# Transformer trunk: chunked gated linear attention, gated feed-forward, spatial gating MLP

A Trainium2 kernel in raw Bass, and a series of changes to it. Each change is traced through the code, then its result is given.

The kernel programs each engine's queue by hand and orders the engines only with counting semaphores. Weights are staged and cut into high and low parts, and `product` issues three matmuls per contraction tile. The attention part walks `NC` chunks of 128 tokens: GpSimd writes decay exponents for seven `LEVELS` into the two slots of `ebuf`, the scalar engine exponentiates them in place, Vector multiplies them with `qk` into `zbuf`, and the tensor engine turns each level into scores that Vector merges into `att`. The sync engine reloads the chunk buffers `al_c`, `xc_hi`, `xc_lo`, `qk` and `v_sb` once their readers have counted themselves done. Many per-chunk thresholds are written as `of(c, per, k)`, meaning `c * per + k`.

## The inputs

The reference program's inputs, by name, type and shape:

~~~text
x: float32 [1, 1024, 1024]
norm_mix: float32 [2, 1024]
norm_ffn: float32 [2, 1024]
norm_final: float32 [1024]
w_ffn_gate: float32 [2, 1024, 2816]
w_ffn_up: float32 [2, 1024, 2816]
w_ffn_down: float32 [2, 2816, 1024]
a_w_in: float32 [1, 1024, 3088]
a_w_gate2: float32 [1, 16, 512]
a_b_gate: float32 [1, 512]
a_g_norm: float32 [1, 256]
a_w_out: float32 [1, 1024, 1024]
b_w_in: float32 [1, 1024, 6144]
b_b_in: float32 [1, 6144]
b_ln_g: float32 [1, 3072]
b_ln_b: float32 [1, 3072]
b_w_s: float32 [1, 8, 128, 128]
b_b_s: float32 [1, 8, 128]
b_w_out: float32 [1, 3072, 1024]
c_w_pw1: float32 [0, 1024, 2048]
c_b_pw1: float32 [0, 2048]
c_w_dw: float32 [0, 31, 1024]
c_b_dw: float32 [0, 1024]
c_ln_g: float32 [0, 1024]
c_ln_b: float32 [0, 1024]
c_w_pw2: float32 [0, 1024, 1024]
c_b_pw2: float32 [0, 1024]
d_w_in: float32 [0, 1024, 2608]
d_pe_k: float32 [0, 32, 64]
d_w_ck1: float32 [0, 2048, 256]
d_w_ck2: float32 [0, 256, 64]
d_pe_v: float32 [0, 32, 64]
d_w_cv1: float32 [0, 2048, 256]
d_w_cv2: float32 [0, 256, 64]
d_w_out: float32 [0, 1024, 1024]
~~~

## The kernel

This version passes the check below. Parts that the changes do not touch are left out, as marked.

~~~python
from contextlib import ExitStack
import numpy as np
import concourse.bass as bass
from concourse import mybir
F32 = mybir.dt.float32
FR = mybir.dt.float32r
U8 = mybir.dt.uint8
ALU = mybir.AluOpType
ACT = mybir.ActivationFunctionType
P = 128
EPS = 1e-6
BANK = 512
GLA_HEADS = 4
GLA_TAU = 16.0
STAGES = 4
LEVELS = [64, 32, 16, 8, 4, 2, 1]
class WeightBlocks:
    def __init__(self, phases):
        self.phase, self.slot, self.landed, self.before = {}, [], [], []
        value, last = [0] * STAGES, [0] * STAGES
        for name, iterations, dmas, slots in phases:
            self.phase[name] = (len(self.slot), len(dmas))
# ... lines 23 to 29 left out
    def at(self, name, i, b):
        first, per = self.phase[name]
        if isinstance(i, int):
            n = first + per * i + b
            return self.slot[n], self.landed[n], n + 1, self.before[n]
        n = first + per + b
        step = self.landed[n + per] - self.landed[n]
        return (self.slot[n], (i - 1) * step + self.landed[n], (i - 1) * per + (n + 1),
                (i - 1) * per + self.before[n])
def trunk_kernel(nc, x, norm_mix, norm_ffn, norm_final, w_ffn_gate, w_ffn_up, w_ffn_down,
# ... lines 40 to 42 left out
    _, S, D = x.shape
    F = w_ffn_gate.shape[2]
    KT = D // P
    TT = S // P
    HALVES = S // BANK
    H = GLA_HEADS
    DK, DV = D // (2 * H), D // H
    RANK = a_w_gate2.shape[1]
    o_k, o_v, o_g, o_a = H * DK, 2 * H * DK, 2 * H * DK + H * DV, 2 * H * DK + 2 * H * DV
    CH = P
    E = b_w_out.shape[1]
    G = b_w_s.shape[1]
    GC = E // G
    GE = GC // P
    FC = 256
    FT = FC // P
    FSTEPS = F // FC
# ... lines 60 to 62 left out
    qk_d = nc.dram_tensor("qk_scratch", (2 * H, P, S), F32).ap()
    v_d = nc.dram_tensor("v_scratch", (S, D), F32).ap()
    al_d = nc.dram_tensor("a_lr_scratch", (RANK, S), F32).ap()
    u_d = nc.dram_tensor("gmlp_v_scratch", (G, TT, P, GC), F32).ap()
# ... lines 67 to 73 left out
    with ExitStack() as top:
        def make(stack, name, shape, dt=F32):
            return stack.enter_context(nc.sbuf_tensor(name, shape, dt))
        def sb(name, shape, dt=F32):
            return make(top, name, shape, dt)
        def sem(name):
            return top.enter_context(nc.semaphore(name))
        ps = top.enter_context(nc.psum_tensor("ps", [P, 8, BANK], F32))
        RING = 6144
# ... lines 83 to 94 left out
        def ga(name, shape, dt=F32):
            return make(gla, name, shape, dt)
# ... lines 97 to 195 left out
        def wait(eng, s, value):
            if not isinstance(value, int) or value > 0:
                eng.wait_ge(s, value)
        def ring(main, more, at, n):
            return main[:, at:at + n] if at < RING else more[:, at - RING:at - RING + n]
        def w_hi(at, n):
            return ring(w_hi_main, w_hi_more, at, n)
        def w_lo(at, n):
            return ring(w_lo_main, w_lo_more, at, n)
        def f32(ap):
            return ap.bitcast(F32)
        def k4(ap):
            return ap.rearrange("p (k t) -> p k t", k=4)
        def tile(t):
            return slice(t * P, (t + 1) * P)
        def half(h):
            return slice(h * BANK, (h + 1) * BANK)
        def of(i, per, k):
            return i * per + k
        def at_gla(m, k):
            return (m % 2) * 8 * BANK + k * BANK
        def at_ffn(b):
            return b * BANK
        def at_gv(b):
            return b * GC
        def at_gp(b):
            return b * GC if b < 8 else 8 * GC + (b - 8) * BANK
        def src_gla(m, k):
            rows = slice(k * P, (k + 1) * P)
            col = [0, o_v, o_k, o_v + BANK, o_g, o_g + BANK][m] if m < 6 else (m - 6) * BANK
            return (a_w_in if m < 6 else a_w_out)[0, rows, col:col + BANK]
# ... lines 227 to 233 left out
        def src_gv(i, b):
            g = i * 2 + b // 8
            return [(0, GC, b_w_in[0, (b % 8) * P:(b % 8 + 1) * P, bass.ds(g * GC + E, GC)])]
        def src_gp(g, b):
            if b < 8:
                return [(0, GC, b_w_in[0, b * P:(b + 1) * P, bass.ds(g * GC, GC)])]
            kt, ch = (b - 8) // 2, (b - 8) % 2
            return [(0, BANK, b_w_out[0, bass.ds(g * GC + kt * P, P), half(ch)])]
# ... lines 242 to 257 left out
        def load_block(sp, name, i, b):
            slot, _, _, before = blocks.at(name, i, b)
            wait(sp, w_lo_done, before)
            for col, n, source in src(name, i, b):
                sp.dma_start(stage[:, slot, col:col + n], source).then_inc(staged[slot], 16)
        def gla_used(m):
            if m < 4:
                return proj_ready, 8 * (m + 1)
            return (g_ready, 2 * NC - 5 + m) if m < 6 else (ao_ready, TT * (m - 5))
        def cut_hi(act, name, i, b, used):
# ... lines 268 to 272 left out
            nc.scalar.activation(w_hi(at, n), stage[:, slot, 0:n], ACT.Copy).then_inc(w_hi_done, 1)
        def cut_lo(pool, name, i, b):
            slot, _, count, _ = blocks.at(name, i, b)
            at, n = place(name, b)
            wait(pool, w_hi_done, count)
            nc.gpsimd.tensor_tensor(w_lo(at, n), stage[:, slot, 0:n], f32(w_hi(at, n)),
                                    ALU.subtract).then_inc(w_lo_done, 1)
        def block_cut(pe, name, i, b):
            wait(pe, w_lo_done, blocks.at(name, i, b)[2])
        def product(pe, bank, s_hi, s_lo, m_hi_, m_lo_, k, last):
            pe.matmul(bank, s_hi, m_hi_, start=(k == 0), stop=False)
            pe.matmul(bank, s_hi, m_lo_, start=False, stop=False)
            return pe.matmul(bank, s_lo, m_hi_, start=False, stop=last)
# ... lines 286 to 298 left out
        def norm_turn(pe, n, t, slot):
            pe.wait_ge(normed[n], t + 1)
            wait(pe, x_lo_done[n], 2 * t)
            for k in range(KT):
                mm = pe.transpose(ps[:, 1 + 2 * (k // 4), tile(k % 4)], slot[:, tile(k)], ident[:, :])
                if k % 4 == 3:
                    mm.then_inc(turned[n], 1)
        def norm_hi(act, n, t):
            for b in range(2):
                act.wait_ge(turned[n], 2 * t + b + 1)
                nc.scalar.activation(x_hi[:, 4 * b:4 * b + 4, tile(t)], k4(ps[:, 1 + 2 * b, :]),
                                     ACT.Copy).then_inc(x_hi_done[n], 1)
        def norm_lo(dve, n, t):
            for b in range(2):
                dve.wait_ge(x_hi_done[n], 2 * t + b + 1)
                nc.vector.tensor_tensor(x_lo[:, 4 * b:4 * b + 4, tile(t)], k4(ps[:, 1 + 2 * b, :]),
                                        f32(x_hi[:, 4 * b:4 * b + 4, tile(t)]),
                                        ALU.subtract).then_inc(x_lo_done[n], 1)
        def level(ap, b):
            return ap.rearrange("p (m two b) -> p m two b", two=2, b=b)
        qk_flat = qk[:, :, :].rearrange("p h t -> p (h t)")
        q_all, k_all = qk_flat[:, 0:H * CH], qk_flat[:, H * CH:2 * H * CH]
        NL = len(LEVELS)
        NC = S // CH
        vb, vg, v_bias = vn[:, 0:2, :], vn[:, 2:6, :], vn[:, 6:8, :]
        def loop(eng, n, body):
            body(0, False)
            with eng.Fori(1, n - 1) as i:
                body(i, False)
            body(n - 1, True)
        block = top.enter_context(nc.Block())
        @block.sync
        def _(sp):
# ... lines 332 to 349 left out
            sp.dma_start(b_gate[:, :], a_b_gate).then_inc(const_ld, 16)
            def chunk_loads(col, which):
                cols = bass.ds(col, CH)
                if which == "al":
                    sp.dma_start(al_c[:, :], al_d[:, cols]).then_inc(al_ld, 16)
                elif which == "xc":
                    sp.dma_start(f32(xc_hi[:, :, :]), f32(x_hi[:, :, cols])).then_inc(xc_ld, 16)
                    sp.dma_start(f32(xc_lo[:, :, :]), f32(x_lo[:, :, cols])).then_inc(xc_ld, 16)
                elif which == "qk":
                    sp.dma_start(qk[:, :, :], qk_d[:, :, cols].rearrange("h p t -> p h t")).then_inc(qk_ld, 16)
                else:
                    sp.dma_start(v_sb[:, :], v_d[cols, :]).then_inc(v_ld, 16)
            for m in range(4):
# ... lines 363 to 365 left out
                if m == 3:
                    sp.wait_ge(turned[0], 2 * TT)
                    sp.wait_ge(x_lo_done[0], 2 * TT)
                    sp.wait_ge(al_stored, 16)
                    chunk_loads(0, "al")
                    chunk_loads(0, "xc")
                for j in range(8):
                    if j < 4:
# ... lines 374 to 379 left out
                    else:
                        sp.wait_ge(v_copied, 8 * (m // 2) + j + 1)
                        dst = v_d[tile(j), half(m // 2)]
                    sp.dma_start(dst, evac[:, q % 4, :]).then_inc(evac_stored[q % 4], 16)
                    if q == 25:
                        for s in range(4):
                            sp.wait_ge(evac_stored[s], 16 * 6)
                        chunk_loads(0, "qk")
            for s in range(4):
                sp.wait_ge(evac_stored[s], 16 * 8)
            chunk_loads(0, "v")
            for b in range(8):
                load_block(sp, "gla", 0, 40 + b)
            def at(value):
                return value if isinstance(value, int) else sp.snap(value)
            def move_y(c, col):
                sp.wait_ge(y_lo_done, of(c, 2, 2))
                cols = bass.ds(col, CH)
                sp.dma_start(f32(x_hi[:, :, cols]), f32(y_hi[:, :, :])).then_inc(y_moved, 16)
                sp.dma_start(f32(x_lo[:, :, cols]), f32(y_lo[:, :, :])).then_inc(y_moved, 16)
            def chunk(c, last):
                before, after = at((c - 1) * CH), at((c + 1) * CH)
                if not isinstance(c, int) or c > 0:
                    move_y(c - 1, before)
                if not last:
                    sp.wait_ge(g_ready, of(c, 2, 2))
                    if not isinstance(c, int) or c < NC - 2:
                        chunk_loads((c + 2) * CH, "al")
                    chunk_loads(after, "xc")
                    sp.wait_ge(qk_decayed, of(c, 2, 2))
                    sp.wait_ge(z_done, of(c, NL, NL))
                    sp.wait_ge(level_ready, of(c, NL + 1, 1))
                    chunk_loads(after, "qk")
                    sp.wait_ge(s_ready, of(c, 2, 2))
                    chunk_loads(after, "v")
            def residual(t):
                sp.dma_start(resid[:, t, :], x_d[t]).then_inc(xr_ld[t // 3 > 0], 16)
            sp.wait_ge(z_ready, 1)
            chunk_loads(CH, "al")
            chunk(0, False)
            with sp.Fori(1, NC - 2) as c:
                chunk(c, False)
            chunk(NC - 2, False)
            chunk(NC - 1, True)
            for b in range(48, 52):
                load_block(sp, "gla", 0, b)
            sp.wait_ge(g_ready, 2 * NC)
            residual(0)
            residual(1)
            sp.wait_ge(qk_decayed, 2 * NC - 1)
            sp.wait_ge(z_done, NL * NC)
            sp.wait_ge(level_ready, (NL + 1) * (NC - 1) + 1)
            residual(2)
            for b in range(52, 56):
                load_block(sp, "gla", 0, b)
            sp.wait_ge(o_ready, 2 * NC)
            for t in range(3, TT):
                residual(t)
            for b in range(56, 60):
                load_block(sp, "gla", 0, b)
            move_y(NC - 1, (NC - 1) * CH)
            for b in range(60, 64):
                load_block(sp, "gla", 0, b)
# ... lines 443 to 488 left out
            def group_loads(g):
                small_loads(g)
                v_loads(g)
# ... lines 492 to 530 left out
            for s in range(2):
                sp.wait_ge(out_stored[s], 16 * TT // 2)
        @block.gpsimd
        def _(pool):
            nc.gpsimd.memset(ones[:, :], 1.0).then_inc(consts_set, 1)
            nc.gpsimd.memset(eps_col[:, :], EPS).then_inc(consts_set, 1)
            for b in range(8):
                cut_lo(pool, "gla", 0, b)
            pool.wait_ge(wa_hi_done, 1)
            nc.gpsimd.tensor_tensor(wa_lo[:, :, :], wa_stage[:, :, :], f32(wa_hi[:, :, :]),
                                    ALU.subtract).then_inc(wa_lo_done, 1)
            for b in range(8, 40):
                cut_lo(pool, "gla", 0, b)
            def chunk(c, last):
                pool.wait_ge(bcum_done, c + 1)
                for n, b in enumerate(LEVELS):
                    bv, ev = level(bcum[:, :], b), level(ebuf[:, n % 2, :], b)
                    edge = bv[:, :, 0, b - 1:b].to_broadcast([P, H * CH // (2 * b), b])
                    wait(pool, z_done, of(c, NL, max(n - 1, 0)))
                    nc.gpsimd.tensor_tensor(ev[:, :, 1, :], bv[:, :, 1, :], edge, ALU.subtract)
                    nc.gpsimd.tensor_tensor(ev[:, :, 0, :], edge, bv[:, :, 0, :],
                                            ALU.subtract).then_inc(exponent_done, 1)
                    if n == 1 and isinstance(c, int) and c == 0:
                        for b5 in range(40, 48):
                            cut_lo(pool, "gla", 0, b5)
                pool.wait_ge(g_silu, of(c, 2, 2))
                gv_ = g_sb[:, :].rearrange("p (h e) -> p h e", h=H)
                for h in range(H):
                    gain = nc.gpsimd.tensor_tensor(gv_[:, h, :], gv_[:, h, :], gnorm_bc[:, :], ALU.mult)
                gain.then_inc(g_gained, 1)
                if last:
                    for b in range(48, 64):
                        cut_lo(pool, "gla", 0, b)
            pool.wait_ge(const_ld, 16 * 6)
            loop(pool, NC, chunk)
            for b in range(8):
                cut_lo(pool, "ffn0", 0, b)
            def ffn_cuts(layer, after):
                name = f"ffn{layer}"
                def step(i, last):
                    for b in range(8, 12):
                        cut_lo(pool, name, i, b)
                    for b in range(8):
                        if not last:
                            cut_lo(pool, name, i + 1, b)
                        elif after:
                            cut_lo(pool, after, 0, b)
                loop(pool, FSTEPS, step)
            ffn_cuts(0, "gv")
            def gv(i, last):
                for b in range(8, 16):
                    cut_lo(pool, "gv", i, b)
                for b in range(8):
                    if not last:
                        cut_lo(pool, "gv", i + 1, b)
                    else:
                        cut_lo(pool, "gp", 0, b)
            loop(pool, G // 2, gv)
            def scale_vn(g):
                pool.wait_ge(ln_ld, of(g, 32, 32))
                for t in range(TT):
                    pool.wait_ge(vn_centred, of(g, TT, t + 1))
                    nc.gpsimd.tensor_tensor(vn[:, t, :], vn[:, t, :], ln_g_bc[:, :], ALU.mult
                                            ).then_inc(vn_scaled, 1)
                    pool.wait_ge(vn_scaled, of(g, TT, t + 1))
                    nc.gpsimd.tensor_tensor(vn[:, t, :], vn[:, t, :], ln_b_bc[:, :], ALU.add
                                            ).then_inc(vn_done, 1)
            scale_vn(0)
            def gp(g, last):
                for b in range(8, 14):
                    cut_lo(pool, "gp", g, b)
                for b in range(8):
                    if not last:
                        cut_lo(pool, "gp", g + 1, b)
                    else:
                        cut_lo(pool, "ffn1", 0, b)
                if not last:
                    scale_vn(g + 1)
            loop(pool, G, gp)
            ffn_cuts(1, None)
        @block.scalar
        def _(act):
# ... lines 613 to 625 left out
            def exp_abs(c):
                act.wait_ge(z_ready, c + 1)
                wait(act, log_a_done, of(c, 1, 0))
                nc.scalar.activation(soft[:, :], ps[:, 2, :], ACT.Abs).then_inc(z_abs, 1)
                act.wait_ge(z_abs, c + 1)
                nc.scalar.activation(soft[:, :], soft[:, :], ACT.Exp, scale=-1.0).then_inc(z_exp, 1)
            def softplus(c):
                act.wait_ge(z_exp, c + 1)
                nc.scalar.activation(soft[:, :], soft[:, :], ACT.Ln, bias=1.0).then_inc(z_soft, 1)
            for m in range(4):
                for j in range(8):
# ... lines 637 to 639 left out
                    if m % 2 == 0:
# ... lines 641 to 643 left out
                        nc.scalar.activation(evac[:, q % 4, :], ps[:, 4 + q % 4, :], ACT.Copy).then_inc(qk_copied, 1)
                    if m == 1 and j == 0:
                        for h in range(HALVES):
                            act.wait_ge(al_ready, h + 1)
                            nc.scalar.activation(al_sb[:, half(h)], ps[0:RANK, 2 * h, :], ACT.Copy
                                                 ).then_inc(al_copied, 1)
            act.wait_ge(al_ld, 16)
            exp_abs(0)
            softplus(0)
            def turn_hi(c):
                wait(act, y_moved, of(c, 32, 0))
                for b in range(2):
                    act.wait_ge(y_turned, of(c, 2, b + 1))
                    nc.scalar.activation(y_hi[:, 4 * b:4 * b + 4, :], k4(ps[:, 6 + b, :]), ACT.Copy
                                         ).then_inc(y_hi_done, 1)
            def cumulated(c):
                act.wait_ge(cum_ready, c + 1)
                wait(act, exponent_done, of(c, NL, 0))
                nc.scalar.activation(bcum[:, :], ps[:, 3, :], ACT.Copy, scale=1.0 / GLA_TAU).then_inc(bcum_done, 1)
            def chunk(c, last):
                first = isinstance(c, int) and c == 0
                def expo(n):
                    act.wait_ge(exponent_done, of(c, NL, n + 1))
                    nc.scalar.activation(ebuf[:, n % 2, :], ebuf[:, n % 2, :], ACT.Exp).then_inc(exp_done, 1)
                expo(0)
                expo(1)
                if first:
                    for b in range(8):
                        cut_hi(act, "gla", 0, 40 + b, gla_used(3))
                act.wait_ge(bcum_done, c + 1)
                wait(act, o_ready, of(c, 2, 0))
                nc.scalar.activation(q_dec[:, :, :], bcum[:, :].rearrange("p (h t) -> p h t", h=H), ACT.Exp
                                     ).then_inc(q_exp, 1)
                if not last:
                    exp_abs(c + 1)
                expo(2)
                if not first:
                    turn_hi(c - 1)
                if not last:
                    softplus(c + 1)
                expo(3)
                if not last:
                    wait(act, k_turned, of(c, 1, 0))
                    for h in range(H):
                        nc.scalar.activation(k_dec[:, h, :], bcum[:, tile(h)], ACT.Exp, scale=-1.0,
                                             bias=bcum[:, h * CH + CH - 1:h * CH + CH]).then_inc(k_exp, 1)
                    wait(act, state_done, of(c, H, 2))
                    nc.scalar.activation(eb_last[:, :], bcum[:, CH - 1::CH], ACT.Exp).then_inc(last_exp, 1)
                expo(4)
                expo(5)
                expo(6)
                if not last:
                    cumulated(c + 1)
                wait(act, y_turned, of(c, 2, 0))
                for b in range(2):
                    act.wait_ge(g_ready, of(c, 2, b + 1))
                    nc.scalar.activation(g_sb[:, half(b)], ps[:, b, :], ACT.Silu).then_inc(g_silu, 1)
                if not last:
                    act.wait_ge(k_turned, c + 1)
                    wait(act, s_ready, of(c, 2, 0))
                    nc.scalar.activation(k_dec_t[:, :, :], k4(ps[:, 2, :]), ACT.Copy).then_inc(k_dec_t_done, 1)
                    act.wait_ge(log_a_done, c + 2)
                else:
                    for b in range(48, 56):
                        cut_hi(act, "gla", 0, b, gla_used(4))
                for h in range(H):
                    act.wait_ge(o_ready, of(c, 2, h // 2 + 1))
                    nc.scalar.activation(soft[:, 0:DV], ps[:, 6 + h // 2, (h % 2) * DV:(h % 2 + 1) * DV],
                                         ACT.Square, accum_out=ostat[:, 0, h:h + 1]).then_inc(o_sq, 1)
                    act.wait_ge(o_sq, of(c, H, h + 1))
                nc.scalar.activation(ostat[:, 1, :], ostat[:, 0, :], ACT.Sqrt, bias=eps_col[:, 0:1],
                                     scale=1.0 / DV).then_inc(o_root, 1)
            for s in range(4):
                act.wait_ge(evac_stored[s], 16 * 8)
            cumulated(0)
            loop(act, NC, chunk)
            turn_hi(NC - 1)
            for b in range(56, 64):
                cut_hi(act, "gla", 0, b, gla_used(5))
            for t in range(TT + 2):
# ... lines 724 to 730 left out
                if t >= 2:
                    norm_hi(act, 1, t - 2)
            def ffn_act(layer, n, after):
                s, name = fsem[layer], f"ffn{layer}"
                before = (go_ready, 16 * G) if layer else gla_used(7)
                def step(i, last):
                    for p in range(4):
# ... lines 738 to 742 left out
                        cut_hi(act, name, i, 8 + p,
                               before if isinstance(i, int) and i == 0 else (s["down_ready"], of(i, 16, 0)))
                        act.wait_ge(s["prod_done"], of(i, 4, p + 1))
                        nc.scalar.activation(h_hi[:, j, half(hf)], prod[:, p % 2, :], ACT.Copy
                                             ).then_inc(s["h_hi_done"], 1)
                    if not last:
                        for b in range(8):
                            cut_hi(act, name, i + 1, b, (s["up_ready"], of(i, 4, 4)))
                        return
                    for t in range(TT + (2 if after else 0)):
                        if t < TT:
                            act.wait_ge(s["down_added"], 16 * i + 2 * t + 2)
                            if after:
                                wait(act, turned[n], 2 * (t - 1))
                                if t < 4:
                                    cut_hi(act, after, 0, 2 * t, (s["up_ready"], of(i, 4, 4)))
                                    cut_hi(act, after, 0, 2 * t + 1, (s["up_ready"], of(i, 4, 4)))
                            else:
                                wait(act, out_stored[t % 2], 16 * (t // 2))
                            norm_square(act, n, t, resid[:, t, :], work[:, t % 2, :])
                        if after and t >= 2:
                            norm_hi(act, n, t - 2)
                loop(act, FSTEPS, step)
            ffn_act(0, 2, "gv")
            def gv(i, last):
                for par in range(2):
                    for t in range(TT):
# ... lines 770 to 775 left out
                        free = (gv_ready, of(i, 16, 8 * par))
                        if par == 0 and isinstance(i, int) and i == 0:
                            free = (fsem[0]["down_ready"], 16 * FSTEPS)
                        if par == 0:
# ... lines 780 to 820 left out
        def _(dve):
# ... lines 822 to 828 left out
            def log_sigmoid(c):
                dve.wait_ge(z_soft, c + 1)
                wait(dve, cum_ready, of(c, 1, 0))
                nc.vector.scalar_tensor_tensor(out=log_a[:, :], in0=ps[:, 2, :], scalar=0.0, in1=soft[:, :],
                                               op0=ALU.min, op1=ALU.subtract).then_inc(log_a_done, 1)
            def scale_q(c):
                dve.wait_ge(qk_ld, of(c, 16, 16))
                nc.vector.tensor_scalar(q_all, q_all, float(DK) ** -0.5, None, ALU.mult).then_inc(q_scaled, 1)
            for m in (1, 3):
                for j in range(8):
                    q = 8 * m + j
                    dve.wait_ge(proj_ready, q + 1)
                    dve.wait_ge(evac_stored[q % 4], 16 * (q // 4))
                    nc.vector.tensor_copy(evac[:, q % 4, :], ps[:, 4 + q % 4, :]).then_inc(v_copied, 1)
                    if m == 3 and j == 6:
                        log_sigmoid(0)
# ... lines 845 to 849 left out
            def turn_lo(c):
                for b in range(2):
                    dve.wait_ge(y_hi_done, of(c, 2, b + 1))
                    nc.vector.tensor_tensor(y_lo[:, 4 * b:4 * b + 4, :], k4(ps[:, 6 + b, :]),
                                            f32(y_hi[:, 4 * b:4 * b + 4, :]), ALU.subtract).then_inc(y_lo_done, 1)
            def chunk(c, last):
                first = isinstance(c, int) and c == 0
                dve.wait_ge(q_scaled, c + 1)
                def keep(n):
                    dve.wait_ge(level_ready, of(c, NL + 1, n + 1))
                    if n == 0:
                        wait(dve, o_ready, of(c, 2, 0))
                    else:
                        dve.wait_ge(level_kept, of(c, NL + 1, n))
                    nc.vector.tensor_copy(tick[:, :], eps_col[:, :])
                    nc.vector.copy_predicated(att[:, :, :], masks[:, n:n + 1, :].to_broadcast([P, H, CH]),
                                              k4(ps[:, 4 + n % 2, :])).then_inc(level_kept, 1)
                for n, b in enumerate(LEVELS):
                    dve.wait_ge(exp_done, of(c, NL, n + 1))
                    if n >= 2:
                        dve.wait_ge(level_ready, of(c, NL + 1, n))
                    else:
                        wait(dve, level_ready, of(c, NL + 1, 0))
                    ev, zv = level(ebuf[:, n % 2, :], b), level(zbuf[:, n % 2, :], b)
                    nc.vector.tensor_tensor(zv[:, :, 1, :], ev[:, :, 1, :], level(q_all, b)[:, :, 1, :], ALU.mult)
                    nc.vector.tensor_tensor(zv[:, :, 0, :], ev[:, :, 0, :], level(k_all, b)[:, :, 0, :],
                                            ALU.mult).then_inc(z_done, 1)
                    keep(n)
                    if n == 2:
                        if not first:
                            turn_lo(c - 1)
                        if not last:
                            log_sigmoid(c + 1)
                    if n == 4:
                        dve.wait_ge(q_exp, c + 1)
                        nc.vector.tensor_tensor(q_dec[:, :, :], q_dec[:, :, :], qk[:, 0:H, :], ALU.mult
                                                ).then_inc(qk_decayed, 1)
                        if not last:
                            dve.wait_ge(k_exp, of(c, H, H))
                            nc.vector.tensor_tensor(k_dec[:, :, :], k_dec[:, :, :], qk[:, H:2 * H, :], ALU.mult
                                                    ).then_inc(qk_decayed, 1)
                keep(NL)
                if not last:
                    scale_q(c + 1)
                    dve.wait_ge(last_exp, c + 1)
                    for h in range(H):
                        dve.wait_ge(s_ready, of(c, 2, h // 2 + 1))
                        nc.vector.scalar_tensor_tensor(
                            out=state[:, h, :], in0=state[:, h, :], scalar=eb_last[:, h:h + 1],
                            in1=ps[:, 3 - h // 2, (h % 2) * DV:(h % 2 + 1) * DV], op0=ALU.mult, op1=ALU.add
                        ).then_inc(state_done, 1)
                dve.wait_ge(o_root, c + 1)
                nc.vector.reciprocal(ostat[:, 2, :], ostat[:, 1, :]).then_inc(o_inv, 1)
                dve.wait_ge(o_inv, c + 1)
                dve.wait_ge(g_gained, c + 1)
                for h in range(H):
                    y = nc.vector.scalar_tensor_tensor(
                        out=g_sb[:, h * DV:(h + 1) * DV], in0=ps[:, 6 + h // 2, (h % 2) * DV:(h % 2 + 1) * DV],
                        scalar=ostat[:, 2, h:h + 1], in1=g_sb[:, h * DV:(h + 1) * DV], op0=ALU.mult, op1=ALU.mult)
                y.then_inc(y_done, 1)
# ... lines 910 to 964 left out
                def stat(par, t):
                    dve.wait_ge(gv_gelu, of(i, 16, 8 * par + t + 1))
                    nc.vector.bn_stats(st6[:, t, :], vg[:, t % 4, :]).then_inc(gv_stat, 1)
# ... lines 968 to 1016 left out
                def centre_two(t):
                    centre(g + 1, 2 * (t - 4), 2)
# ... lines 1019 to 1022 left out
        def _(pe):
            pe.wait_ge(const_ld, 16)
            for t in range(TT // 2):
                norm_turn(pe, 0, t, xn0[:, t % 2, :])
            pe.wait_ge(x_lo_done[0], TT)
            def gate_logits(c):
                pe.wait_ge(al_ld, of(c, 16, 16))
                if not isinstance(c, int) or c > 0:
                    pe.wait_ge(state_done, of(c, H, 2 - H))
                pe.matmul(ps[:, 2, :], al_c[:, :], w_gate2[:, :], start=True, stop=False)
                pe.matmul(ps[:, 2, :], ones[:, :], b_gate[:, :], start=False, stop=True).then_inc(z_ready, 1)
            def cumulate(c):
                pe.wait_ge(log_a_done, c + 1)
                for h in range(H):
                    mm = pe.matmul(ps[:, 3, tile(h)], log_a[:, tile(h)], causal[:, :], start=True, stop=True)
                mm.then_inc(cum_ready, 1)
            for m in range(4):
# ... lines 1040 to 1046 left out
                for j in range(8):
                    q = 8 * m + j
                    if q == 4:
                        pe.wait_ge(x_lo_done[0], 2 * TT)
                    if q == 28:
                        pe.wait_ge(const_ld, 16 * 6)
                        pe.wait_ge(consts_set, 2)
                        gate_logits(0)
                    if j < 4 and m:
                        wait(pe, qk_copied if m % 2 else v_copied, 8 * ((m - 1) // 2) + j + 5)
                    elif j >= 4:
                        wait(pe, v_copied if m % 2 else qk_copied, 8 * (m // 2) + j - 3)
                    for k in range(KT):
                        if j == 0:
# ... lines 1061 to 1076 left out
            pe.wait_ge(state_done, 2)
            def turn_y(c):
                pe.wait_ge(y_done, c + 1)
                for k in range(KT):
                    mm = pe.transpose(ps[:, 6 + k // 4, tile(k % 4)], g_sb[:, tile(k)], ident[:, :])
                    if k % 4 == 3:
                        mm.then_inc(y_turned, 1)
            def chunk(c, last):
                first = isinstance(c, int) and c == 0
                def gate(b, k0, k1):
                    if b == 0:
                        pe.wait_ge(xc_ld, of(c, 32, 32))
                    if k0 == 0:
                        wait(pe, g_silu, of(c, 2, b - 1))
                    for k in range(k0, k1):
                        if first:
                            block_cut(pe, "gla", 0, 8 * (4 + b) + k)
                        at = at_gla(4 + b, k)
                        mm = product(pe, ps[:, b, :], xc_hi[:, k, :], xc_lo[:, k, :], w_hi(at, BANK), w_lo(at, BANK),
                                     k, k == KT - 1)
                    if k1 == KT:
                        mm.then_inc(g_ready, 1)
                def lvl(n):
                    if not first or n >= 2:
                        pe.wait_ge(level_kept, of(c, NL + 1, n - 1))
                    if n == 0:
                        pe.wait_ge(q_scaled, c + 1)
                    else:
                        pe.wait_ge(z_done, of(c, NL, n))
                    for h in range(H):
                        z = zbuf[:, (n - 1) % 2, tile(h)]
                        mm = pe.matmul(ps[:, 4 + n % 2, tile(h)], qk[:, H + h, :] if n == 0 else z,
                                       qk[:, h, :] if n == 0 else z, start=True, stop=True)
                    mm.then_inc(level_ready, 1)
                lvl(0)
                gate(0, 0, KT)
                lvl(1)
                if not last:
                    gate_logits(c + 1)
                if not first:
                    turn_y(c - 1)
                lvl(2)
                gate(1, 0, KT // 2)
                lvl(3)
                lvl(4)
                gate(1, KT // 2, KT)
                if not last:
                    cumulate(c + 1)
                for n in range(5, NL + 1):
                    lvl(n)
                if not last:
                    pe.wait_ge(qk_decayed, of(c, 2, 2))
                    for h in range(H):
                        mm = pe.transpose(ps[:, 2, tile(h)], k_dec[:, h, :], ident[:, :])
                    mm.then_inc(k_turned, 1)
                if last:
                    pe.wait_ge(qk_decayed, 2 * c + 1)
                wait(pe, y_lo_done, of(c, 2, 0))
                wait(pe, state_done, of(c, H, 2))
                pe.wait_ge(level_kept, of(c, NL + 1, NL + 1))
                pe.wait_ge(v_ld, of(c, 16, 16))
                for h in range(H):
                    o = ps[:, 6 + h // 2, (h % 2) * DV:(h % 2 + 1) * DV]
                    pe.matmul(o, q_dec[:, h, :], state[:, h, :], start=True, stop=False)
                    mm = pe.matmul(o, att[:, h, :], v_sb[:, h * DV:(h + 1) * DV], start=False, stop=True)
                    if h % 2:
                        mm.then_inc(o_ready, 1)
                if not last:
                    pe.wait_ge(k_dec_t_done, c + 1)
                    pe.wait_ge(bcum_done, c + 2)
                    for h in range(H):
                        mm = pe.matmul(ps[:, 3 - h // 2, (h % 2) * DV:(h % 2 + 1) * DV], k_dec_t[:, h, :],
                                       v_sb[:, h * DV:(h + 1) * DV], start=True, stop=True)
                        if h % 2:
                            mm.then_inc(s_ready, 1)
            loop(pe, NC, chunk)
            for q in range(2 * TT):
                t, ch = q % TT, q // TT
                wait(pe, ao_added, q - 3)
                if ch == 0:
                    pe.wait_ge(y_moved, 32 * (t + 1))
                if q == 2:
                    pe.wait_ge(y_lo_done, 2 * NC)
                for k in range(KT):
                    if t == 0:
                        block_cut(pe, "gla", 0, 48 + 8 * ch + k)
                    at = at_gla(6 + ch, k)
                    mm = product(pe, ps[:, 4 + q % 4, :], x_hi[:, k, tile(t)], x_lo[:, k, tile(t)], w_hi(at, BANK),
                                 w_lo(at, BANK), k, k == KT - 1)
                mm.then_inc(ao_ready, 1)
                if q == 0:
                    turn_y(NC - 1)
                if ch and t >= 2:
                    norm_turn(pe, 1, t - 2, work[:, (t - 2) % 2, :])
            def ffn_pe(layer, n_in, n):
                s, name = fsem[layer], f"ffn{layer}"
                def step(i, last):
                    first = isinstance(i, int) and i == 0
                    for p in range(4):
                        hf, j = p // 2, p % 2
                        if first:
                            pe.wait_ge(x_lo_done[n_in], TT if p == 0 else 2 * TT)
                        wait(pe, s["silu_done"], of(i, 4, p - 1))
                        for which, bank in ((0, p % 2), (1, 2 + p % 2)):
                            if which:
                                wait(pe, s["prod_done"], of(i, 4, p - 1))
                            for k in range(KT):
                                if p == 0 and which == 0:
                                    block_cut(pe, name, i, k)
                                col = at_ffn(k) + which * FC + j * P
                                mm = product(pe, ps[:, bank, :], w_hi(col, P), w_lo(col, P), x_hi[:, k, half(hf)],
                                             x_lo[:, k, half(hf)], k, k == KT - 1)
                                if first and p == 0 and which == 0 and k == 3:
                                    norm_turn(pe, n_in, TT - 2, work[:, (TT - 2) % 2, :])
                            mm.then_inc(s["up_ready" if which else "gate_ready"], 1)
                            if first and p == 0 and which == 0:
                                norm_turn(pe, n_in, TT - 1, work[:, (TT - 1) % 2, :])
                    for t in range(TT):
                        if t % 4 == 0:
                            pe.wait_ge(s["h_lo_done"], of(i, 4, 2 + t // 2))
                        for ch in range(2):
                            q = 2 * t + ch
                            wait(pe, s["down_added"], of(i, 16, q - 3))
                            for k in range(FT):
                                if q == 0 or (q == 1):
                                    block_cut(pe, name, i, 8 + 2 * k + ch)
                                at = at_ffn(8 + 2 * k + ch)
                                mm = product(pe, ps[:, 4 + q % 4, :], h_hi[:, k, tile(t)], h_lo[:, k, tile(t)],
                                             w_hi(at, BANK), w_lo(at, BANK), k, k == FT - 1)
                            mm.then_inc(s["down_ready"], 1)
                        if last and n != 4 and t >= 2:
                            norm_turn(pe, n, t - 2, work[:, (t - 2) % 2, :])
                loop(pe, FSTEPS, step)
            ffn_pe(0, 1, 2)
            def gv(i, last):
                first = isinstance(i, int) and i == 0
                for par in range(2):
                    for t in range(TT):
                        if first and par == 0:
                            pe.wait_ge(x_lo_done[2], 2 * t + 2)
                        wait(pe, gv_biased, of(i, 16, 8 * par + t - 3))
                        for k in range(KT):
# ... lines 1219 to 1223 left out
                        mm.then_inc(gv_ready, 1)
                        if first and par == 0 and t < 2:
                            norm_turn(pe, 2, TT - 2 + t, work[:, (TT - 2 + t) % 2, :])
            loop(pe, G // 2, gv)
# ... lines 1228 to 1273 left out
_INS = ["x", "norm_mix", "norm_ffn", "norm_final", "w_ffn_gate", "w_ffn_up", "w_ffn_down",
        "a_w_in", "a_w_gate2", "a_b_gate", "a_g_norm", "a_w_out",
        "b_w_in", "b_b_in", "b_ln_g", "b_ln_b", "b_w_s", "b_b_s", "b_w_out"]
def _constants():
    s, t = np.arange(P)[:, None], np.arange(P)[None, :]
    levels = [s == t] + [(s // (2 * b) == t // (2 * b)) & (s // b % 2 == 0) & (t // b % 2 == 1) for b in LEVELS]
    return {"level_masks": np.stack(levels, 1).astype(np.float32),
            "causal_matrix": (s <= t).astype(np.float32),
            "identity": np.eye(P, dtype=np.float32)}
def kernel(**inputs):
# ... lines 1284 to 1289 left out
    for name, a in given.items():
        arrays[f"in_{name}"] = a
        args.append(nc.dram_tensor(f"in_{name}", a.shape, mybir.dt.from_np(a.dtype), kind="ExternalInput").ap())
    shape = given["x"].shape
    args.append(nc.dram_tensor("out_0", shape, F32, kind="ExternalOutput").ap())
# ... lines 1295 to 1298 left out
~~~

## The check

Each version is built for the chip and then run in the instruction-level simulator with its race detector on. The run must end, and the outputs must be finite and agree with the reference within bounds. A version can fail by a data race (a PSUM bank conflict among them), a semaphore race, a deadlock, NaN or inf, wrong values, a read of memory that it has not written, or a refusal by the build. The simulator fills memory that was never written with NaN and refuses most reads of bytes that still belong to an earlier tile.

## Change 1, to the kernel above

~~~diff
--- before.py
+++ after.py
@@ -399,12 +399,15 @@
                 sp.dma_start(f32(x_lo[:, :, cols]), f32(y_lo[:, :, :])).then_inc(y_moved, 16)
             def chunk(c, last):
                 before, after = at((c - 1) * CH), at((c + 1) * CH)
+                second = at(c + 2)
+                two_after = at(second * CH)
                 if not isinstance(c, int) or c > 0:
                     move_y(c - 1, before)
                 if not last:
                     sp.wait_ge(g_ready, of(c, 2, 2))
                     if not isinstance(c, int) or c < NC - 2:
-                        chunk_loads((c + 2) * CH, "al")
+                        sp.wait_ge(z_ready, second)
+                        chunk_loads(two_after, "al")
                     chunk_loads(after, "xc")
                     sp.wait_ge(qk_decayed, of(c, 2, 2))
                     sp.wait_ge(z_done, of(c, NL, NL))
@@ -546,7 +549,7 @@
                 for n, b in enumerate(LEVELS):
                     bv, ev = level(bcum[:, :], b), level(ebuf[:, n % 2, :], b)
                     edge = bv[:, :, 0, b - 1:b].to_broadcast([P, H * CH // (2 * b), b])
-                    wait(pool, z_done, of(c, NL, max(n - 1, 0)))
+                    wait(pool, z_done, of(c, NL, n - 1) if not isinstance(c, int) or c * NL + n > 1 else 0)
                     nc.gpsimd.tensor_tensor(ev[:, :, 1, :], bv[:, :, 1, :], edge, ALU.subtract)
                     nc.gpsimd.tensor_tensor(ev[:, :, 0, :], edge, bv[:, :, 0, :],
                                             ALU.subtract).then_inc(exponent_done, 1)
~~~

The sync `chunk` snaps `c + 2` and its column, waits for `z_ready` before reloading `al_c`, and the GpSimd `chunk` uses `n - 1` without clamping in its `z_done` wait. Two things are to be checked: whether `z_ready` at `second` means that `gate_logits(c + 1)` has read `al_c`, and whether the level-0 wait covers Vector's last read of `ebuf[:, 0, :]` in the preceding chunk.

`gate_logits(c + 1)` issues two matmuls: the first reads `al_c`, and the second carries `then_inc(z_ready, 1)`. The Trainium skill's TensorE page states that matmuls complete in program order, so `z_ready` at `c + 2` means that `al_c` has been read. That call waits for `al_ld` at `16 * (c + 2)`, which the loads of columns 0 to `c + 1` supply before this one. The new wait is reachable and sufficient.

`NL` is 7, so level 6 of one chunk and level 0 of the next both use `ebuf[:, 0, :]`. Vector raises `z_done` once per level, on the second multiply that reads `ev`. For `c` = 1 and `n` = 0 GpSimd now waits for `of(1, 7, -1)` = 6, which covers levels 0 to 5 of chunk 0.

`bcum_done` does not close the gap. `cumulated(1)` waits for `exponent_done` at 7 and for `cum_ready`, and `cumulate(1)` waits for `log_a_done`, which Vector raises at level 2. The `g_silu` wait that ends GpSimd's chunk 0 rests on `gate(1, KT // 2, KT)`, which the tensor engine issues before `lvl(5)`. GpSimd's first subtraction can therefore write slot 0 of `ebuf` while Vector's level 6 still reads it: a data race.

Verdict: it fails with a data race.

Result: the version failed with a data race.

~~~text
RaceCondition: Single-core race (core 0)
WRITE(ebuf) without proper synchronization with prior op READ(ebuf) which is DVE instruction #81, but this WRITE is only synchronized with DVE instructions through #78.
Prior Instruction I-4394 : DVE TensorTensor wait:S[level_ready]>=6 out=[dt.float32@zbuf_set+1:[[1024, 128], [2, 256]]] in=[dt.float32@ebuf_set+1:[[1024, 128], [2, 256]], dt.float32@qk_set+1:[[1024, 128], [2, 256]]] op=AluOpType.mult 
Current Instruction I-1656 :  PL TensorTensor wait:S[z_done]>=R[Pool_tmp_1653] out=[dt.float32@ebuf_set+64:[[1024, 128], [128, 4], [1, 64]]] in=[dt.float32@bcum_set+64:[[512, 128], [128, 4], [1, 64]], dt.float32@bcum_set+63:[[512, 128], [128, 4], [0, 64]]] op=AluOpType.subtract 
~~~

## Change 2, to the kernel above

~~~diff
--- before.py
+++ after.py
@@ -1099,6 +1099,8 @@
                 def lvl(n):
                     if not first or n >= 2:
                         pe.wait_ge(level_kept, of(c, NL + 1, n - 1))
+                    else:
+                        pe.wait_ge(v_copied, 13 if n == 0 else 16)
                     if n == 0:
                         pe.wait_ge(q_scaled, c + 1)
                     else:
@@ -1119,11 +1121,14 @@
                 gate(1, 0, KT // 2)
                 lvl(3)
                 lvl(4)
-                gate(1, KT // 2, KT)
+                gate(1, KT // 2, 6)
                 if not last:
                     cumulate(c + 1)
-                for n in range(5, NL + 1):
-                    lvl(n)
+                lvl(5)
+                gate(1, 6, 7)
+                lvl(6)
+                gate(1, 7, KT)
+                lvl(7)
                 if not last:
                     pe.wait_ge(qk_decayed, of(c, 2, 2))
                     for h in range(H):
@@ -1163,9 +1168,9 @@
                     at = at_gla(6 + ch, k)
                     mm = product(pe, ps[:, 4 + q % 4, :], x_hi[:, k, tile(t)], x_lo[:, k, tile(t)], w_hi(at, BANK),
                                  w_lo(at, BANK), k, k == KT - 1)
+                    if q == 1 and k == 3:
+                        turn_y(NC - 1)
                 mm.then_inc(ao_ready, 1)
-                if q == 0:
-                    turn_y(NC - 1)
                 if ch and t >= 2:
                     norm_turn(pe, 1, t - 2, work[:, (t - 2) % 2, :])
             def ffn_pe(layer, n_in, n):
@@ -1175,7 +1180,7 @@
                     for p in range(4):
                         hf, j = p // 2, p % 2
                         if first:
-                            pe.wait_ge(x_lo_done[n_in], TT if p == 0 else 2 * TT)
+                            pe.wait_ge(x_lo_done[n_in], TT + 2 if p == 0 else 2 * TT)
                         wait(pe, s["silu_done"], of(i, 4, p - 1))
                         for which, bank in ((0, p % 2), (1, 2 + p % 2)):
                             if which:
~~~

The tensor engine gains first-chunk `v_copied` waits, spreads the end of `gate(1)` among `lvl(5)` to `lvl(7)`, issues `turn_y(NC - 1)` later, and raises an `x_lo_done` threshold. Two things are to be checked: whether bank 1's accumulation and all waits on `g_ready` survive the later `gate(1)` slices, and whether `x_lo_done[n_in]` reaches `TT + 2` from `norm_turn` calls issued before that wait.

`gate(1)` now covers `k` 0–3, 4–5, 6 and 7, each once. `start` is set only at `k == 0`; between the slices `lvl` writes banks 4 and 5 and `cumulate` bank 3. The Trainium skill's PSUM page confines a start's clearing to its own bank, so bank 1 keeps its sum. Only the slice ending at `KT` raises `g_ready`. Ahead of it, `lvl(5)`, `lvl(6)` and `cumulate(c + 1)` need `z_done`, `level_kept` and `log_a_done`, and the exponentials feeding them precede the scalar queue's `Silu` wait on `g_ready`. What the sync queue holds behind `g_ready` serves later chunks or the code after them. No circle forms.

`x_lo_done` gains 2 per tile and `TT` is 8, so the threshold is 10. `norm_turn` for tile `TT - 2`, inside the same first product, waits for 12 before transposing, and no other `norm_turn` lies between. Tiles 0 to 5 were therefore turned earlier.

`v_copied` reaches 16 from projections and a `gate_logits(0)` issued before `chunk(0)`; 13 is the copy out of bank 4 at `q` = 28. `turn_y(NC - 1)` writes banks 6 and 7 while `q == 1` fills bank 5, and `q == 2` first waits for `y_lo_done`.

Verdict: it passes the check.

Result: the version passed the check.

## Change 3, to the kernel above

~~~diff
--- before.py
+++ after.py
@@ -659,6 +659,7 @@
             def cumulated(c):
                 act.wait_ge(cum_ready, c + 1)
                 wait(act, exponent_done, of(c, NL, 0))
+                wait(act, last_exp, of(c, 1, 0))
                 nc.scalar.activation(bcum[:, :], ps[:, 3, :], ACT.Copy, scale=1.0 / GLA_TAU).then_inc(bcum_done, 1)
             def chunk(c, last):
                 first = isinstance(c, int) and c == 0
@@ -679,9 +680,10 @@
                 expo(2)
                 if not first:
                     turn_hi(c - 1)
+                expo(3)
                 if not last:
                     softplus(c + 1)
-                expo(3)
+                expo(4)
                 if not last:
                     wait(act, k_turned, of(c, 1, 0))
                     for h in range(H):
@@ -689,7 +691,6 @@
                                              bias=bcum[:, h * CH + CH - 1:h * CH + CH]).then_inc(k_exp, 1)
                     wait(act, state_done, of(c, H, 2))
                     nc.scalar.activation(eb_last[:, :], bcum[:, CH - 1::CH], ACT.Exp).then_inc(last_exp, 1)
-                expo(4)
                 expo(5)
                 expo(6)
                 if not last:
~~~

On the scalar engine, `expo(3)` moves ahead of `softplus(c + 1)`, `expo(4)` moves ahead of the `k_dec` exponentials, and `cumulated` also waits for `last_exp`. Two things are to be checked: whether `expo(3)` can finish before Vector's `log_sigmoid(c + 1)` receives `z_soft`, and whether `last_exp` has reached the count that `cumulated` awaits from instructions issued earlier on the same engine.

`expo(3)` waits for `exponent_done` at `7 * c + 4`, and GpSimd's level 3 waits for `z_done` at `7 * c + 2`, which Vector's levels 0 and 1 supply. Vector calls `log_sigmoid(c + 1)` only at `n == 2`, so its wait for `z_soft` cannot hold `expo(3)` back. `expo(4)` rests on `z_done` at `7 * c + 3`, which level 2 raises before `keep(2)` and `log_sigmoid`.

Vector asks for `k_exp` only after `keep(4)`, and the `k_dec` exponentials wait for `k_turned` at `c`, a count from earlier chunks, so their later position closes no circle. The `expo` calls still run from 0 to 6, and every `exp_done` count names the same level.

`cumulated(c + 1)` is called in `chunk(c)` and asks for `last_exp` at `c + 1`. Each chunk before the last issues one `eb_last` activation with that increment, ahead of `cumulated`, so chunks 0 to `c` supply `c + 1`. The Trainium skill's PSUM page calls the ScalarE queue strict FIFO. `cumulated(0)` asks for 0, which `wait` skips. `bcum` is overwritten only after `eb_last` has read it.

Verdict: it passes the check.

Result: the version passed the check.
